# Transformer layer with stick-breaking and forgetting attention, gated mixing and convolutional feed-forward

A Trainium2 kernel in raw Bass, and a series of changes to it. Each change is traced through the code, then its result is given.

The kernel runs as phases of per-engine instruction streams, ordered against each other within a phase by counting semaphores. In the attention phase iteration i handles two heads of the stick-breaking branch in slots 0 to 15 and two heads of the forgetting branch in slots 16 to 31, one block of 128 queries to a slot. TensorE writes `scores[n % 2]`, and ScalarE and VectorE make weights from it in the tile `prob[b]`. From four slots later each pair of blocks is turned through `turn_ps`, split into `pth` and `ptl`, and accumulated in `pv`; ScalarE copies part of `pv` to `otmp`, VectorE adds the rest into `ost`, and the sync engine stores it. At the start `prob[5]`, `prob[6]` and `prob[7]` also hold the forget-gate scan until `cum_stored` shows that it is in DRAM.

## The inputs

The reference program's inputs, by name, type and shape:

~~~text
x: float32 [1, 1024, 1024]
g_mix: float32 [1, 1024]
w_in: float32 [1, 1024, 5128]
b_forget: float32 [1, 8]
b_gate: float32 [1, 2048]
g_q: float32 [1, 64]
g_k: float32 [1, 64]
w_o_sb: float32 [1, 512, 1024]
w_o_fox: float32 [1, 512, 1024]
w_out: float32 [1, 1024, 1024]
g_ffn: float32 [1, 1024]
w_up: float32 [1, 1024, 5632]
conv_w: float32 [1, 3, 5632]
conv_b: float32 [1, 5632]
w_down: float32 [1, 2816, 1024]
~~~

## The kernel

This version passes the check below. Parts that the changes do not touch are left out, as marked.

~~~python
from contextlib import ExitStack
import concourse.bass as bass
from concourse import mybir
F32 = mybir.dt.float32
F32R = mybir.dt.float32r
ALU = mybir.AluOpType
ACT = mybir.ActivationFunctionType
P = 128
S = 1024
D = 1024
H = 8
HD = 64
FF = 2816
EPS = 1e-6
NEG = -1e30
KT = D // P
TB = S // P
HALF = 512
FT = FF // P
PAIRS = H // 2
OFF_FOX = 3 * H * HD
OFF_FORGET = 2 * OFF_FOX
OFF_GATE = OFF_FORGET + H
SB, FX = 0, 1
def after(eng, sem, value):
    if isinstance(value, int) and value <= 0:
        return
    eng.wait_ge(sem, value)
BLOCKS = 4 * TB
SLOTS = BLOCKS + 4
CHUNK_MMS = 3 * KT
CHUNKS = [dict(target=(FX, SB)[k // 6], c=k % 6, start=3 * k, slots=3 if k < 11 else 2) for k in range(12)]
def block_of(n):
    return n // TB, n % TB, (n // TB) % 2, n // (2 * TB)
def chunk_at(n):
    for k in CHUNKS:
        if 0 <= n - k["start"] < k["slots"]:
            per = CHUNK_MMS // k["slots"]
            return k["target"], k["c"], per * (n - k["start"]), per * (n - k["start"] + 1)
    return None
def copied_at(n):
    for k in CHUNKS:
        if n == k["start"] + k["slots"]:
            return k["target"], k["c"]
    return None
def make_schedule(last):
    groups, aux, e, g = [[] for _ in range(SLOTS)], [None] * SLOTS, 0, 0
    for n in range(SLOTS):
        k = n - n % 2
        if k >= 4:
            q = (k - 4) // 2
            p = q % (TB // 2)
            mine = range(p + 1)
            split = (p + 2) // 2
            for j in (mine[:split] if n % 2 == 0 else mine[split:]):
                groups[n].append(dict(e=e, g=g, q=q, p=p, j=j, unit=(2 * q) // TB))
                e, g = e + 1, g + 1
        done = copied_at(n)
        if done and (done[1] >= 4 or done[0] == FX) and not (last and done[0] == SB):
            aux[n] = dict(e=e, c=done[1], target=done[0])
            e += 1
    return groups, aux, e, g
SCHEDULES = {last: make_schedule(last) for last in (False, True)}
EVENTS, NGROUPS = SCHEDULES[False][2:]
assert EVENTS % 2 == 0 and NGROUPS % 2 == 0
PRO_EVENTS = 2
def v_event(aux, target, c):
    return next(a["e"] for a in aux if a and a["target"] == target and a["c"] == c)
def last_event_of_pair(groups, q):
    return max(g["e"] for gs in groups for g in gs if g["q"] == q)
def last_group_of_pair(groups, q):
    return max(g["g"] for gs in groups for g in gs if g["q"] == q)
def build(nc, x, g_mix, w_in, b_forget, b_gate, g_q, g_k, w_o_sb, w_o_fox, w_out, g_ffn, w_up,
          conv_w, conv_b, w_down, out):
    o_dram = nc.dram_tensor("attn_out_t", (2 * PAIRS * P, S), F32, kind="Internal").ap()
    cum_dram = nc.dram_tensor("neg_cum_forget", (H, S), F32, kind="Internal").ap()
    x2_dram = nc.dram_tensor("mid_residual", (S, D), F32, kind="Internal").ap()
# ... lines 78 to 81 left out
    with ExitStack() as whole:
        def maker(ctx):
            def sb(name, shape, dt=F32):
                return ctx.enter_context(nc.sbuf_tensor(name, shape, dt))
            def ps(name, shape=(P, S)):
                return ctx.enter_context(nc.psum_tensor(name, list(shape), F32))
            def sem(name):
                return ctx.enter_context(nc.semaphore(name))
# ... lines 90 to 105 left out
        with ExitStack() as ctx:
# ... lines 107 to 125 left out
            def _(sp):
                def load(t, j):
                    after(sp, xn_done, t - 1)
                    sp.dma_start(xt[j][:], x[0, bass.ds(t * P, P), :]).then_inc(x_in[j], 16)
                load(0, 0)
                sp.dma_start(gain[:], g_mix.to_broadcast([P, D])).then_inc(gain_in, 16)
                load(1, 1)
                for c in range(3):
                    sp.dma_start(rows[0:2 * FT, c, :], conv_w[0, c].rearrange("(a b) -> a b", b=P)).then_inc(consts_in, 16)
                sp.dma_start(rows[0:2 * FT, 3, :], conv_b[0].rearrange("(a b) -> a b", b=P)).then_inc(consts_in, 16)
                sp.dma_start(rows[0:16, 4, :], b_gate[0].rearrange("(a b) -> a b", b=P)).then_inc(consts_in, 16)
                with nc.allow_non_contiguous_dma(reason="a few gains, one to a partition"):
                    for half in range(2):
                        for c, g in ((0, g_q), (1, g_k)):
                            sp.dma_start(gqk[HD * half:HD * half + HD, c:c + 1], g.rearrange("a b -> b a")).then_inc(small_in, 16)
                    sp.dma_start(bfc[:], b_forget.rearrange("a b -> b a")).then_inc(small_in, 16)
                with sp.Fori(1, TB // 2) as i:
                    for j in range(2):
                        load(2 * i + j, j)
            @block.gpsimd
            def _(pool):
                pool.memset(ident[:], 0.0).then_inc(const0, 1)
                pool.memset(mask_f[:], 0.0).then_inc(const0, 1)
                pool.memset(zero[:], 0.0)
                pool.memset(head_ones[:], 0.0).then_inc(const0, 1)
                pool.wait_ge(const0, 3)
                pool.affine_select(out=ident[:], in_=ident[:], compare_op=ALU.not_equal, fill=1.0,
                                   base=0, pattern=[[-1, P]], channel_multiplier=1).then_inc(const1, 1)
                pool.affine_select(out=mask_f[:, SB, :], in_=mask_f[:, SB, :], compare_op=ALU.is_gt, fill=NEG,
                                   base=0, pattern=[[-1, P]], channel_multiplier=1).then_inc(const1, 1)
                pool.affine_select(out=mask_f[:, FX, :], in_=mask_f[:, FX, :], compare_op=ALU.is_ge, fill=NEG,
                                   base=0, pattern=[[-1, P]], channel_multiplier=1).then_inc(const1, 1)
                for half in range(2):
                    pool.wait_ge(const1, 3 + half)
                    r = slice(HD * half, HD * half + HD)
                    pool.memset(head_ones[r, r], 1.0).then_inc(const1, 1)
                pool.wait_ge(const1, 5)
                pool.tensor_copy(maskr[:], mask_f[:]).then_inc(const2, 1)
                pool.tensor_copy(identr[:], ident[:]).then_inc(const2, 1)
            @block.scalar
            def _(act):
# ... lines 167 to 173 left out
                def high(t, j):
                    act.wait_ge(tr_done, t + 1)
                    act.activation(hTh[:, :, bass.ds(t * P, P)], turned[j][:].rearrange("p (k t) -> p k t", k=KT), ACT.Copy).then_inc(hi_done, 1)
                act.wait_ge(eps_set, 1)
                stats(0, 0)
# ... lines 179 to 187 left out
            def _(dve):
                dve.memset(eps_t[:], EPS).then_inc(eps_set, 1)
                dve.wait_ge(gain_in, 16)
                def norm(t, j):
# ... lines 192 to 195 left out
                    dve.scalar_tensor_tensor(out=xn[j][:], in0=xt[j][:], scalar=stat[:, 2, j:j + 1], in1=gain[:],
                                             op0=ALU.mult, op1=ALU.mult).then_inc(xn_done, 1)
                def low(t, j):
                    dve.wait_ge(hi_done, t + 1)
# ... lines 200 to 212 left out
                dve.wait_ge(small_in, 80)
                dve.tensor_scalar(gqk[:, 2:3], gqk[:, 0:1], HD ** -0.5, None, ALU.mult).then_inc(gq_done, 1)
            @block.tensor
            def _(pe):
# ... lines 217 to 234 left out
        with ExitStack() as ctx:
# ... lines 236 to 275 left out
            def ordinal(i, target, c):
                return 8 + 12 * i + c + (6 if target == SB else 0)
            def qk_ordinal(i, target, c):
                return 4 + 8 * i + c + (4 if target == SB else 0)
            @block.sync
            def _(sp):
                def load(w, slot, col):
                    after(sp, w_low, w - 1)
                    sp.dma_start(raw[slot][:], win_v[:, :, bass.ds(col, P)]).then_inc(raw_in[slot], 16)
                def double_k(br, f):
                    sp.wait_ge(qk_low, f + 1)
                    sp.wait_ge(qk_high, f + 1)
                    for t in (kh, kl):
                        sp.dma_start(t[br][0][HD:P, :].bitcast(F32), t[br][0][0:HD, :].bitcast(F32)).then_inc(k_doubled[br], 16)
                        sp.dma_start(t[br][1][0:HD, :].bitcast(F32), t[br][1][HD:P, :].bitcast(F32)).then_inc(k_doubled[br], 16)
                def store(i, br):
                    sp.wait_ge(o_done, 16 * i + 8 * (br + 1))
                    sp.dma_start(o_dram[bass.ds((i + PAIRS * br) * P, P), :], ost[:]).then_inc(o_stored, 16)
                load(0, 0, OFF_FORGET)
                load(1, 1, 0)
                load(2, 0, H * HD)
                load(3, 1, 2 * H * HD)
                load(4, 0, OFF_FOX)
                load(5, 1, OFF_FOX + H * HD)
                sp.wait_ge(fgd, 4)
                sp.dma_start(cum_dram[:, :], prob[7][0:H, :]).then_inc(cum_stored, 16)
                double_k(SB, 3)
                sp.wait_ge(cum_stored, 16)
                def iteration(i, last):
                    w = 4 + 6 * i
                    load(w + 2, 0, OFF_FOX + 2 * H * HD + i * P)
                    after(sp, fx_w, 16 * i)
                    for h in range(2):
                        sp.dma_start(cumf[h][:], cum_dram[bass.ds(2 * i + h, 1), :].to_broadcast([P, S])).then_inc(cum_in, 16)
                    if not last:
                        load(w + 3, 1, (i + 1) * P)
                        load(w + 4, 0, H * HD + (i + 1) * P)
                    double_k(FX, qk_ordinal(i, FX, 3))
                    if not last:
                        load(w + 5, 1, 2 * H * HD + (i + 1) * P)
                    store(i, SB)
                    if not last:
                        load(w + 6, 0, OFF_FOX + (i + 1) * P)
                        load(w + 7, 1, OFF_FOX + H * HD + (i + 1) * P)
                        double_k(SB, qk_ordinal(i, SB, 3))
                    store(i, FX)
                with sp.Fori(0, PAIRS - 1) as i:
                    iteration(i, False)
                iteration(PAIRS - 1, True)
                sp.wait_ge(o_stored, 16 * 2 * PAIRS)
            @block.gpsimd
            def _(pool):
                def split(w, turn, slot):
                    pool.wait_ge(raw_in[slot], 16 * turn + 16)
                    after(pool, proj_done, 2 * w - 2)
                    pool.tensor_tensor(wh[slot][:], raw[slot][:], zero3, ALU.add).then_inc(w_high, 1)
                    pool.wait_ge(w_high, w + 1)
                    pool.tensor_tensor(wl[slot][:], raw[slot][:], wh[slot][:].bitcast(F32), ALU.subtract).then_inc(w_low, 1)
                for w in range(4):
                    split(w, w // 2, w % 2)
                with pool.Fori(0, PAIRS - 1) as i:
                    for c in range(6):
                        split(4 + 6 * i + c, 2 + 3 * i + c // 2, c % 2)
                for c in range(3):
                    i = PAIRS - 1
                    split(4 + 6 * i + c, 2 + 3 * i + c // 2, c % 2)
            @block.tensor
            def _(pe):
# ... lines 344 to 369 left out
                def iteration(i, last):
                    groups, aux = SCHEDULES[last][:2]
                    pending = None
                    def weigh(g):
# ... lines 374 to 379 left out
                        for kb in range(2):
                            for pt in (pth, ptl):
                                first = g["j"] == 0 and kb == 0 and pt is pth
                                final = diag and kb == 1 and pt is ptl
                                if diag and kb == 1:
                                    mm = pe.matmul(pv[:, P:2 * P], v[br][:, 2 * g["j"] + kb, h, :],
                                                   pt[slot][:, 2 * P:3 * P], start=False, stop=final)
                                else:
                                    mm = pe.matmul(pv[:, 0:2 * P], v[br][:, 2 * g["j"] + kb, h, :],
                                                   pt[slot][:, 2 * P * kb:2 * P * kb + 2 * P], start=first, stop=False)
                        mm.then_inc(pv_done, 1)
                    def score(n):
                        if n < BLOCKS:
                            unit, b, h, br = block_of(n)
                            if b == 0 and h == 0:
                                if br == SB:
                                    pe.wait_ge(qk_low, 8 * i + 4)
                                    pe.wait_ge(qk_high, 8 * i + 4)
                                else:
                                    pe.wait_ge(qk_low, qk_ordinal(i, FX, 3) + 1)
                                    pe.wait_ge(qk_high, qk_ordinal(i, FX, 3) + 1)
                                pe.wait_ge(k_doubled[br], 64 * i + 64)
                            after(pe, score_used, BLOCKS * i + max(n - 1, 0))
                            width = P * (b + 1)
                            for c0 in range(0, width, HALF):
                                c1 = min(c0 + HALF, width)
                                o = scores[n % 2]
                                q_t = qs[br][h][:, b * P:(b + 1) * P]
                                pe.matmul(o[:, c0:c1], q_t, kh[br][h][:, c0:c1], start=True, stop=False)
                                mm = pe.matmul(o[:, c0:c1], q_t, kl[br][h][:, c0:c1], start=False, stop=(c1 < width))
                            mm = pe.matmul(o[:, width - P:width], identr[:], maskr[:, br, :], start=False, stop=True)
                            mm.then_inc(scored, 1)
# ... lines 412 to 417 left out
                    for n in range(SLOTS):
# ... lines 419 to 421 left out
                        for g in groups[n]:
# ... lines 423 to 425 left out
                            else:
                                pe.wait_ge(fx_w, 16 * i + blk - 15)
                            turn_free(g["e"], i)
                            o, col = turn_ps[g["e"] % 2], 0
# ... lines 430 to 446 left out
                            turn_free(a["e"], i)
                            if a["c"] >= 4:
                                turn_v(ordinal(i, a["target"], a["c"]), a["e"])
                            else:
                                pe.wait_ge(squared, 4 * i + a["c"] + 1)
                                pe.matmul(turn_ps[a["e"] % 2][:], head_ones[:], sqt[:], start=True, stop=True).then_inc(turned, 1)
                    weigh(pending)
                with pe.Fori(0, PAIRS - 1) as i:
                    iteration(i, False)
                iteration(PAIRS - 1, True)
            @block.scalar
            def _(act):
                act.preload_act_table_set("natural_log_exp_and_others")
                act.wait_ge(eps_set, 1)
                def stage_copy(k, c, scale, qk_before, e_before):
                    act.wait_ge(proj_done, k + 1)
                    if c in (0, 5):
                        after(act, turned, e_before)
                    else:
                        after(act, qk_low, qk_before)
                        after(act, qk_high, qk_before)
                    act.activation(stage[:], proj[:], ACT.Copy, scale=scale).then_inc(staged, 1)
                def split_high(target, c, ordi):
                    t = slice(HALF * (c % 2), HALF * (c % 2) + HALF)
                    dst = qs[target] if c < 2 else kh[target]
                    act.activation(dst[0][0:HD, t], stage[0:HD, :], ACT.Copy)
                    act.activation(dst[1][HD:P, t], stage[HD:P, :], ACT.Copy).then_inc(qk_high, 1)
                def v_high(target, c, e):
                    dst = v[target][:, 4 * (c % 2):4 * (c % 2) + 4, :, 0:HD]
# ... lines 476 to 478 left out
                for c in range(2):
                    t = slice(HALF * c, HALF * c + HALF)
                    act.wait_ge(proj_done, c + 1)
                    act.activation(prob[6][0:H, 0:HALF] if c == 0 else prob[5][0:H, 0:HALF], proj[0:H, :], ACT.Identity, bias=bfc[:, 0:1]).then_inc(staged, 1)
                act.wait_ge(staged, 2)
                for c in range(2):
                    xg = prob[6][0:H, 0:HALF] if c == 0 else prob[5][0:H, 0:HALF]
                    act.activation(prob[7][0:H, HALF * c:HALF * c + HALF], xg, ACT.Abs).then_inc(fg, 1)
                act.wait_ge(fg, 2)
                act.activation(prob[7][0:H, :], prob[7][0:H, :], ACT.Exp, scale=-1.0).then_inc(fg, 1)
                act.wait_ge(fg, 3)
                act.activation(prob[7][0:H, :], prob[7][0:H, :], ACT.Ln, bias=1.0).then_inc(fg, 1)
                for c in range(6):
                    k = 2 + c
# ... lines 493 to 497 left out
                        act.wait_ge(turned, c - 4 + 1)
                        v_high(SB, c, c - 4)
                def iteration(i, last):
                    groups, aux = SCHEDULES[last][:2]
                    e0 = PRO_EVENTS + EVENTS * i
                    def group_high(g):
                        w = (4 if g["j"] < g["p"] else 3) * P
                        act.wait_ge(turned, e0 + g["e"] + 1)
                        after(act, pv_done, NGROUPS * i + max(g["g"] - 1, 0))
                        act.activation(pth[g["g"] % 2][:, 0:w], turn_ps[g["e"] % 2][:, 0:w], ACT.Copy).then_inc(turned_h, 1)
                    for n in range(SLOTS + 1):
                        gs = groups[n] if n < SLOTS else []
                        copied = copied_at(n)
                        if copied and not (last and copied[0] == SB):
                            target, c = copied
                            k = ordinal(i, target, c)
                            e_before = 0
                            if c == 5:
                                e_before = e0 + v_event(aux, target, 4) + 1
                            elif c == 0:
                                if target == FX:
                                    e_before = e0
                                else:
                                    e_before = e0 + v_event(aux, FX, 5) + 1
                            stage_copy(k, c, HD ** -0.5 if (target == SB and c < 2) else 1.0,
                                       qk_ordinal(i, target, min(c, 4)), e_before)
                        if n >= 6 and n % 2 == 0:
                            q = (n - 6) // 2
                            h = (2 * q // TB) % 2
                            act.wait_ge(pv_done, NGROUPS * i + last_group_of_pair(groups, q) + 1)
                            after(act, o_done, 16 * i + max(q - 1, 0))
                            src, dst = (slice(HD, P), slice(0, HD)) if h == 0 else (slice(0, HD), slice(HD, P))
                            act.activation(otmp[q % 2][dst, :], pv[src, 0:2 * P], ACT.Copy).then_inc(half_out, 1)
                        if copied and copied[0] == FX and copied[1] < 4:
                            act.wait_ge(staged, ordinal(i, *copied) + 1)
# ... lines 533 to 537 left out
                        if fin and fin[0] == FX and fin[1] < 4:
                            act.wait_ge(turned, e0 + fin_e + 1)
                            act.activation(sqt[:], turn_ps[fin_e % 2][:], ACT.Ln, scale=1.0 / HD, bias=eps_t[:, 0:1]).then_inc(turned_h, 1)
                            act.wait_ge(turned_h, e0 + fin_e + 1)
                            act.activation(sqt[:], sqt[:], ACT.Exp, scale=-0.5).then_inc(inv_rms, 1)
                        if fin and fin[1] >= 4:
                            act.wait_ge(turned, e0 + fin_e + 1)
                            after(act, pv_done, NGROUPS * i + (0 if fin[0] == FX else NGROUPS // 2))
                            v_high(fin[0], fin[1], fin_e)
                        if n < BLOCKS:
                            unit, b, h, br = block_of(n)
                        if gs:
                            group_high(gs[0])
                        if n < 2 * TB:
                            pr, s = prob[b], scores[n % 2]
                            act.wait_ge(scored, BLOCKS * i + n + 1)
                            after(act, turned, e0 + (last_event_of_pair(groups, n // 2 - 4) + 1 if n >= TB else 0))
                            if n == 5:
                                act.wait_ge(cum_stored, 16)
                            act.activation(pr[:], s[:, 0:P * (b + 1)], ACT.Abs).then_inc(absd, 1)
                            act.wait_ge(absd, 16 * i + n + 1)
                            act.activation(pr[:], pr[:], ACT.Exp, scale=-1.0).then_inc(expd, 1)
                            for g in gs[1:]:
                                group_high(g)
                            act.wait_ge(expd, 16 * i + n + 1)
                            act.activation(pr[:], pr[:], ACT.Ln, bias=1.0).then_inc(lned, 1)
                        else:
                            for g in gs[1:]:
                                group_high(g)
                        if 1 <= n <= 2 * TB:
                            pb = prob[(n - 1) % TB]
                            act.wait_ge(score_used, BLOCKS * i + n)
                            act.activation(pb[:], pb[:], ACT.Exp).then_inc(sb_w, 1)
                        if 2 * TB <= n < BLOCKS:
                            act.wait_ge(score_used, BLOCKS * i + n + 1)
                            act.activation(prob[b][:], prob[b][:], ACT.Exp, scale=-1.0, bias=row_max[:, n:n + 1],
                                           accum_out=den[:, n:n + 1]).then_inc(fx_exp, 1)
                        if fin:
                            target, c = fin
                            if c < 4:
                                if c == 0:
                                    after(act, scored, BLOCKS * i + (0 if target == FX else 16))
                                if target == FX:
# ... lines 581 to 588 left out
            def _(dve):
# ... lines 590 to 604 left out
                for c in range(2):
                    xg = prob[6][0:H, 0:HALF] if c == 0 else prob[5][0:H, 0:HALF]
                    dve.wait_ge(fg, 2)
                    dve.tensor_scalar(xg, xg, 0.0, None, ALU.min).then_inc(fgd, 1)
                dve.wait_ge(fg, 4)
                dve.wait_ge(fgd, 2)
                dve.tensor_tensor_scan(prob[7][0:H, 0:HALF], prob[7][0:H, 0:HALF], prob[6][0:H, 0:HALF], 0.0, ALU.add, ALU.subtract).then_inc(fgd, 1)
                dve.wait_ge(fgd, 3)
                dve.tensor_tensor_scan(prob[7][0:H, HALF:S], prob[7][0:H, HALF:S], prob[5][0:H, 0:HALF], prob[7][0:H, HALF - 1:HALF], ALU.add, ALU.subtract).then_inc(fgd, 1)
                for c in range(6):
                    if c < 4:
# ... lines 616 to 620 left out
                def iteration(i, last):
                    groups, aux = SCHEDULES[last][:2]
                    e0 = PRO_EVENTS + EVENTS * i
                    def group_low(g):
                        w = (4 if g["j"] < g["p"] else 3) * P
                        dve.wait_ge(turned_h, e0 + g["e"] + 1)
                        dve.tensor_tensor(ptl[g["g"] % 2][:, 0:w], turn_ps[g["e"] % 2][:, 0:w],
                                          pth[g["g"] % 2][:, 0:w].bitcast(F32), ALU.subtract).then_inc(turned_l, 1)
                    for n in range(SLOTS + 1):
                        gs = groups[n] if n < SLOTS else []
                        if n >= 6 and n % 2 == 0:
                            q = (n - 6) // 2
                            h, br, p = (2 * q // TB) % 2, q // 8, q % (TB // 2)
                            r = slice(0, HD) if h == 0 else slice(HD, P)
                            dve.wait_ge(half_out, 16 * i + q + 1)
                            if q % 8 == 0:
                                after(dve, o_stored, 32 * i + 16 * br)
                            dve.tensor_tensor(ost[r, 2 * P * p:2 * P * (p + 1)], pv[r, 0:2 * P], otmp[q % 2][r, :], ALU.add).then_inc(o_done, 1)
                        if n < BLOCKS:
                            unit, b, h, br = block_of(n)
                        if 2 * TB < n <= BLOCKS:
                            m = n - 1
                            f = m - 2 * TB
                            dve.wait_ge(fx_exp, 16 * i + f + 1)
                            dve.reciprocal(rden[:, m:m + 1], den[:, m:m + 1]).then_inc(inv_den, 1)
                            dve.wait_ge(inv_den, 16 * i + f + 1)
                            dve.tensor_scalar(prob[m % TB][:], prob[m % TB][:], rden[:, m:m + 1], None, ALU.mult).then_inc(fx_w, 1)
                        fin = copied_at(n - 1) if n else None
                        if fin and last and fin[0] == SB:
                            fin = None
                        fin_e = aux[n - 1]["e"] if fin and aux[n - 1] else None
                        def finish_aux():
                            if not fin:
                                return
                            target, c = fin
                            if c >= 4:
                                dve.wait_ge(turned_h, e0 + fin_e + 1)
                                v_low(target, c, fin_e)
                            elif target == FX:
                                dve.wait_ge(inv_rms, 4 * i + c + 1)
                                dve.scalar_tensor_tensor(out=stage[:], in0=stage[:], scalar=gqk[:, 2:3] if c < 2 else gqk[:, 1:2],
                                                         in1=sqt[:], op0=ALU.mult, op1=ALU.mult).then_inc(turned_l, 1)
                        finish_aux()
                        if gs:
                            group_low(gs[0])
                        if n < 2 * TB:
                            pr, s, w = prob[b], scores[n % 2], P * (b + 1)
                            dve.wait_ge(lned, 16 * i + n + 1)
                            dve.scalar_tensor_tensor(out=pr[:], in0=s[:, 0:w], scalar=0.0, in1=pr[:], op0=ALU.max, op1=ALU.add).then_inc(summed, 1)
                            for g in gs[1:]:
                                group_low(g)
                            dve.wait_ge(summed, 16 * i + n + 1)
                            dve.tensor_tensor_scan(pr[:, ::-1], pr[:, ::-1], pr[:, ::-1], 0.0, ALU.add, ALU.bypass).then_inc(scanned, 1)
                            dve.wait_ge(scanned, 16 * i + n + 1)
                            dve.tensor_tensor(pr[:], s[:, 0:w], pr[:], ALU.subtract).then_inc(score_used, 1)
                        elif n < BLOCKS:
                            w = P * (b + 1)
                            dve.wait_ge(scored, BLOCKS * i + n + 1)
                            dve.wait_ge(turned, e0 + last_event_of_pair(groups, n // 2 - 4) + 1)
                            if b == 0 and h == 0:
                                dve.wait_ge(cum_in, 32 * i + 32)
                            dve.memset(tick[:, n:n + 1], 0.0)
                            dve.tensor_tensor_reduce(out=prob[b][:], in0=scores[n % 2][:, 0:w], in1=cumf[h][:, 0:w], scale=-1.0,
                                                     scalar=3.0e38, op0=ALU.add, op1=ALU.min,
                                                     accum_out=row_max[:, n:n + 1]).then_inc(score_used, 1)
                            for g in gs[1:]:
                                group_low(g)
                        else:
                            for g in gs[1:]:
                                group_low(g)
                        if fin and fin[1] < 4:
                            dve.wait_ge(qk_high, qk_ordinal(i, *fin) + 1)
                            split_low(*fin)
                with dve.Fori(0, PAIRS - 1) as i:
                    iteration(i, False)
                iteration(PAIRS - 1, True)
        mixing = whole.enter_context(ExitStack())
        sbm, _, _ = maker(mixing)
        mix = sbm("mix", [P, KT, S])
        with ExitStack() as ctx:
            sb, ps, sem = maker(ctx)
# ... lines 702 to 742 left out
            def _(pool):
                def split(m, i, j, t):
                    w, slot = 3 * m + t, (3 * j + t) % 2
                    count = {0: {(0, 0): 1, (0, 2): 3, (1, 1): 4}, 1: {(0, 1): 1, (1, 0): 2, (1, 2): 4}}[slot][(j, t)]
                    pool.wait_ge(raw_in[slot], 16 * (4 * i + count))
                    after(pool, w_used, w - 1)
                    pool.tensor_tensor(wh[slot][:], raw[slot][:], zero3, ALU.add).then_inc(w_high, 1)
                    pool.wait_ge(w_high, w + 1)
                    pool.tensor_tensor(wl[slot][:], raw[slot][:], wh[slot][:].bitcast(F32), ALU.subtract).then_inc(w_low, 1)
                for t in range(6):
                    split(t // 3, 0, t // 3, t % 3)
                with pool.Fori(1, KT // 2) as i:
                    for t in range(6):
                        split(2 * i + t // 3, i, t // 3, t % 3)
# ... lines 757 to 786 left out
            def _(act):
                for k in range(KT):
                    act.wait_ge(o_in[k % 2], 16 * (k // 2) + 16)
                    act.activation(oh[:, k, :], sig[k % 2][:], ACT.Copy).then_inc(o_high, 1)
                def output_tile(m):
                    for b in range(2):
                        act.wait_ge(w_used, 3 * m + b + 1)
                        if isinstance(m, int) and m == 0:
                            act.wait_ge(o_low, KT)
                        after(act, mixed, m)
                        act.activation(sig[b][:], gate_ps[b][:], ACT.Sigmoid,
                                       bias=cols[:, 4, bass.ds(m + b * KT, 1)]).then_inc(sig_done, 1)
                output_tile(0)
                with act.Fori(1, KT) as m:
                    output_tile(m)
            @block.vector
            def _(dve):
                for k in range(KT):
                    dve.wait_ge(o_high, k + 1)
                    dve.tensor_tensor(ol[:, k, :], sig[k % 2][:], oh[:, k, :].bitcast(F32), ALU.subtract).then_inc(o_low, 1)
                def output_tile(m):
                    dve.wait_ge(w_used, 3 * m + 3)
                    for b in range(2):
                        dve.wait_ge(sig_done, 2 * m + b + 1)
                        dve.tensor_tensor(sig[b][:], sig[b][:], y_ps[b][:], ALU.mult).then_inc(mulled, 1)
                    dve.wait_ge(mulled, 2 * m + 2)
                    dve.tensor_tensor(mix[:, bass.ds(m, 1), :].rearrange("p a b -> p (a b)"), sig[0][:], sig[1][:], ALU.add).then_inc(mixed, 1)
                with dve.Fori(0, KT) as m:
                    output_tile(m)
        with ExitStack() as ctx:
# ... lines 817 to 893 left out
            def _(act):
                for k in range(KT):
                    act.wait_ge(w_in_s[k % 2], 16 * (k // 2) + 16)
                    act.activation(woh[:, k, :], xn[k % 2][:], ACT.Copy).then_inc(w_high, 1)
                    if k < 2:
                        act.activation(mh[k][:], mix[:, :, k * P:(k + 1) * P], ACT.Copy).then_inc(m_high, 1)
                act.wait_ge(eps_set, 1)
                act.wait_ge(w_low, KT)
# ... lines 902 to 908 left out
                def mix_high(t, j):
                    act.wait_ge(proj_done, t - 1)
                    act.activation(mh[j][:], mix[:, :, bass.ds(t * P, P)], ACT.Copy).then_inc(m_high, 1)
                def high(t, j):
                    act.wait_ge(tr_done, t + 1)
                    act.activation(hTh[:, :, bass.ds(t * P, P)], turned[j][:].rearrange("p (k t) -> p k t", k=KT), ACT.Copy).then_inc(hi_done, 1)
                stats(0, 0)
                mix_high(2, 0)
# ... lines 917 to 932 left out
            def _(dve):
# ... lines 934 to 941 left out
                def norm(t, j, turn):
                    dve.wait_ge(proj_done, t + 1)
                    dve.wait_ge(x_in[j], 16 * turn + 16)
                    dve.tensor_tensor(xt[j][:], proj[j][:], xt[j][:], ALU.add).then_inc(x2_done, 1)
                    dve.wait_ge(root_done, t + 1)
                    after(dve, xn_done, t - 1)
                    dve.reciprocal(stat[:, 2, j:j + 1], stat[:, 1, j:j + 1]).then_inc(inv_done, 1)
                    dve.wait_ge(inv_done, t + 1)
                    dve.scalar_tensor_tensor(out=xn[j][:], in0=xt[j][:], scalar=stat[:, 2, j:j + 1], in1=gain[:],
                                             op0=ALU.mult, op1=ALU.mult).then_inc(xn_done, 1)
                def mix_low(t, j):
                    dve.wait_ge(m_high, t + 1)
                    dve.tensor_tensor(ml[j][:], mix[:, :, bass.ds(t * P, P)], mh[j][:].bitcast(F32), ALU.subtract).then_inc(m_low, 1)
# ... lines 955 to 978 left out
        with ExitStack() as ctx:
# ... lines 980 to 990 left out
            def _(sp):
                for c in range(2):
                    sp.dma_start(raw[c][:], wup_v[:, :, c * FF:c * FF + P]).then_inc(raw_in[c], 16)
                with sp.Fori(1, FT) as f:
                    for c in range(2):
                        sp.wait_ge(w_low, 2 * f + c - 1)
                        sp.dma_start(raw[c][:], wup_v[:, :, bass.ds(f * P + c * FF, P)]).then_inc(raw_in[c], 16)
            @block.gpsimd
            def _(pool):
                with pool.Fori(0, FT) as f:
                    for c in range(2):
                        pool.wait_ge(w_high, 2 * f + c + 1)
                        pool.tensor_tensor(wl[c][:], raw[c][:], wh[c][:].bitcast(F32), ALU.subtract).then_inc(w_low, 1)
            @block.tensor
            def _(pe):
                def tile(f, j):
                    for c in range(2):
                        pe.wait_ge(w_low, 2 * f + c + 1)
                        after(pe, tap0, 2 * f + c - 3)
                        for kt in range(KT):
                            for stat_, mov in ((wh, hTh), (wh, hTl), (wl, hTh)):
                                for h in range(2):
                                    mm = pe.matmul(u_ps[j][c][:, HALF * h:HALF * h + HALF], stat_[c][:, kt, :],
                                                   mov[:, kt, HALF * h:HALF * h + HALF],
                                                   start=(kt == 0 and stat_ is wh and mov is hTh),
                                                   stop=(kt == KT - 1 and stat_ is wl))
                        mm.then_inc(u_done, 1)
                tile(0, 0)
                tile(1, 1)
                with pe.Fori(1, FT // 2) as i:
                    tile(2 * i, 0)
                    tile(2 * i + 1, 1)
            @block.scalar
            def _(act):
                def w_split(f, c):
                    act.wait_ge(raw_in[c], 16 * f + 16)
                    after(act, u_done, 2 * f + c - 1)
                    act.activation(wh[c][:], raw[c][:], ACT.Copy).then_inc(w_high, 1)
                def evacuate(f, j, c):
                    act.wait_ge(u_done, 2 * f + c + 1)
# ... lines 1031 to 1054 left out
            def _(dve):
                def tile(f, j):
                    for c in range(2):
                        dve.wait_ge(tap2, 2 * f + c + 1)
                        dve.scalar_tensor_tensor(out=u[j][c][:, 1:S], in0=u_ps[j][c][:, 0:S - 1], scalar=cols[:, 1, bass.ds(f + c * FT, 1)],
                                                 in1=u[j][c][:, 1:S], op0=ALU.mult, op1=ALU.add).then_inc(tap1, 1)
                        dve.wait_ge(tap1, 2 * f + c + 1)
                        dve.scalar_tensor_tensor(out=u[j][c][:, 2:S], in0=u_ps[j][c][:, 0:S - 2], scalar=cols[:, 0, bass.ds(f + c * FT, 1)],
                                                 in1=u[j][c][:, 2:S], op0=ALU.mult, op1=ALU.add).then_inc(tap0, 1)
                    dve.wait_ge(silu_done, f + 1)
                    dve.wait_ge(tap0, 2 * f + 2)
                    dve.tensor_tensor(act_t[:, bass.ds(f, 1), :].rearrange("p a b -> p (a b)"), u[j][0][:], u[j][1][:], ALU.mult).then_inc(act_done, 1)
                with dve.Fori(0, FT // 2) as i:
                    tile(2 * i, 0)
                    tile(2 * i + 1, 1)
        with ExitStack() as ctx:
# ... lines 1071 to 1083 left out
            QT = HALF // P
            @block.sync
            def _(sp):
                for half in range(2):
                    for j in range(2):
                        after(sp, w_low, j - 1 + half * FT)
                        sp.dma_start(raw[j][:], w_down[0, j * P:(j + 1) * P, :]).then_inc(raw_in[j], 16)
                    with sp.Fori(1, FT // 2) as i:
                        for j in range(2):
                            sp.wait_ge(w_low, 2 * i + j - 1 + half * FT)
                            sp.dma_start(raw[j][:], w_down[0, bass.ds((2 * i + j) * P, P), :]).then_inc(raw_in[j], 16)
            @block.gpsimd
            def _(pool):
                for half in range(2):
                    for t in range(QT):
                        if half:
                            pool.wait_ge(stored[t], 16)
                        pool.dma_start(x2[t][:], x2_dram[(QT * half + t) * P:(QT * half + t + 1) * P, :]).then_inc(x2_in[t], 16)
                    with pool.Fori(0, FT // 2) as i:
                        for j in range(2):
                            g = 2 * i + j + half * FT
                            pool.wait_ge(w_high, g + 1)
                            pool.tensor_tensor(wl[j][:], raw[j][:], wh[j][:].bitcast(F32), ALU.subtract).then_inc(w_low, 1)
            @block.tensor
            def _(pe):
                def step(half, f, j, first, last):
# ... lines 1110 to 1112 left out
                    for t in range(QT):
                        if first and half:
                            pe.wait_ge(summed, t + 1)
                        for stat_, mov in ((ah, wh), (ah, wl), (al, wh)):
                            for c in range(2):
# ... lines 1118 to 1130 left out
            def _(act):
                def step(half, f, j, turn):
                    g = half * FT + f
                    act.wait_ge(raw_in[j], 16 * turn + 16)
                    after(act, used, g - 1)
                    act.activation(wh[j][:], raw[j][:], ACT.Copy).then_inc(w_high, 1)
                    act.activation(ah[j][:], act_t[:, bass.ds(f, 1), HALF * half:HALF * half + HALF].rearrange("p a b -> p (a b)"),
                                   ACT.Copy).then_inc(a_high, 1)
                def out_store(half, t):
                    act.wait_ge(summed, QT * half + t + 1)
                    act.dma_start(out[0, (QT * half + t) * P:(QT * half + t + 1) * P, :], x2[t][:]).then_inc(stored[t], 16)
                step(0, 0, 0, 0)
# ... lines 1143 to 1177 left out
_INS = ["x", "g_mix", "w_in", "b_forget", "b_gate", "g_q", "g_k", "w_o_sb", "w_o_fox", "w_out",
        "g_ffn", "w_up", "conv_w", "conv_b", "w_down"]
def kernel(**inputs):
# ... lines 1181 to 1185 left out
    for name in _INS:
        a = np.ascontiguousarray(inputs[name])
        arrays[f"in_{name}"] = a
        args.append(nc.dram_tensor(f"in_{name}", a.shape, mybir.dt.from_np(a.dtype), kind="ExternalInput").ap())
    out = nc.dram_tensor("out", (1, S, D), F32, kind="ExternalOutput").ap()
# ... lines 1191 to 1194 left out
~~~

## The check

Each version is built for the chip and then run in the instruction-level simulator with its race detector on. The run must end, and the outputs must be finite and agree with the reference within bounds. A version can fail by a data race (a PSUM bank conflict among them), a semaphore race, a deadlock, NaN or inf, wrong values, a read of memory that it has not written, or a refusal by the build. The simulator fills memory that was never written with NaN and refuses most reads of bytes that still belong to an earlier tile.

## Change 1, to the kernel above

~~~diff
--- before.py
+++ after.py
@@ -27,11 +27,12 @@
         return
     eng.wait_ge(sem, value)
 BLOCKS = 4 * TB
+PAIR_ORDER = (0, 3, 1, 2)
 SLOTS = BLOCKS + 4
 CHUNK_MMS = 3 * KT
 CHUNKS = [dict(target=(FX, SB)[k // 6], c=k % 6, start=3 * k, slots=3 if k < 11 else 2) for k in range(12)]
 def block_of(n):
-    return n // TB, n % TB, (n // TB) % 2, n // (2 * TB)
+    return n // TB, 2 * PAIR_ORDER[n % TB // 2] + n % 2, (n // TB) % 2, n // (2 * TB)
 def chunk_at(n):
     for k in CHUNKS:
         if 0 <= n - k["start"] < k["slots"]:
@@ -49,7 +50,7 @@
         k = n - n % 2
         if k >= 4:
             q = (k - 4) // 2
-            p = q % (TB // 2)
+            p = PAIR_ORDER[q % (TB // 2)]
             mine = range(p + 1)
             split = (p + 2) // 2
             for j in (mine[:split] if n % 2 == 0 else mine[split:]):
@@ -391,7 +392,7 @@
                     def score(n):
                         if n < BLOCKS:
                             unit, b, h, br = block_of(n)
-                            if b == 0 and h == 0:
+                            if n % (2 * TB) == 0:
                                 if br == SB:
                                     pe.wait_ge(qk_low, 8 * i + 4)
                                     pe.wait_ge(qk_high, 8 * i + 4)
@@ -552,7 +553,7 @@
                             pr, s = prob[b], scores[n % 2]
                             act.wait_ge(scored, BLOCKS * i + n + 1)
                             after(act, turned, e0 + (last_event_of_pair(groups, n // 2 - 4) + 1 if n >= TB else 0))
-                            if n == 5:
+                            if n == 2 * min(PAIR_ORDER.index(3), PAIR_ORDER.index(2)):
                                 act.wait_ge(cum_stored, 16)
                             act.activation(pr[:], s[:, 0:P * (b + 1)], ACT.Abs).then_inc(absd, 1)
                             act.wait_ge(absd, 16 * i + n + 1)
@@ -630,7 +631,7 @@
                         gs = groups[n] if n < SLOTS else []
                         if n >= 6 and n % 2 == 0:
                             q = (n - 6) // 2
-                            h, br, p = (2 * q // TB) % 2, q // 8, q % (TB // 2)
+                            h, br, p = (2 * q // TB) % 2, q // 8, PAIR_ORDER[q % (TB // 2)]
                             r = slice(0, HD) if h == 0 else slice(HD, P)
                             dve.wait_ge(half_out, 16 * i + q + 1)
                             if q % 8 == 0:
@@ -644,7 +645,8 @@
                             dve.wait_ge(fx_exp, 16 * i + f + 1)
                             dve.reciprocal(rden[:, m:m + 1], den[:, m:m + 1]).then_inc(inv_den, 1)
                             dve.wait_ge(inv_den, 16 * i + f + 1)
-                            dve.tensor_scalar(prob[m % TB][:], prob[m % TB][:], rden[:, m:m + 1], None, ALU.mult).then_inc(fx_w, 1)
+                            pb = prob[block_of(m)[1]]
+                            dve.tensor_scalar(pb[:], pb[:], rden[:, m:m + 1], None, ALU.mult).then_inc(fx_w, 1)
                         fin = copied_at(n - 1) if n else None
                         if fin and last and fin[0] == SB:
                             fin = None
@@ -677,7 +679,7 @@
                             w = P * (b + 1)
                             dve.wait_ge(scored, BLOCKS * i + n + 1)
                             dve.wait_ge(turned, e0 + last_event_of_pair(groups, n // 2 - 4) + 1)
-                            if b == 0 and h == 0:
+                            if n == 2 * TB:
                                 dve.wait_ge(cum_in, 32 * i + 32)
                             dve.memset(tick[:, n:n + 1], 0.0)
                             dve.tensor_tensor_reduce(out=prob[b][:], in0=scores[n % 2][:, 0:w], in1=cumf[h][:, 0:w], scale=-1.0,
~~~

The change visits block pairs in the order (0, 3, 1, 2) through block_of, make_schedule and the `ost` columns, and indexes the `fx_w` scaling by block_of. Two things are to be checked: whether the `fx_w` scaling acts on the tile whose `den` column it uses, and whether the `sb_w` exponential on `prob[(n - 1) % TB]` acts on the tile that `score_used` has just released.

In slot n of the forgetting branch ScalarE's Exp acts on `prob[b]`, with b from block_of(n), and accumulates into `den[:, n:n + 1]`. One slot later VectorE sets m = n - 1, waits for `fx_exp`, inverts column m, waits for `inv_den` and multiplies `prob[block_of(m)[1]]`. Tile and column both belong to slot m: m = 18 gives block 6 and column 18. This place holds.

For the `sb_w` exponential, slots 0 to 7 hold blocks 0, 1, 6, 7, 2, 3, 4, 5. `pb = prob[(n - 1) % TB]` agrees at n = 1 and n = 2, where it names `prob[0]` and `prob[1]`. At n = 3 the wait is for `score_used` at 3, raised by slot 2's subtraction into `prob[6]`, yet the index gives `prob[2]`. The first other write of `prob[2]` is the Abs of slot 4, later on the same ScalarE queue, and the printed prologue writes only `prob[5]`, `prob[6]` and `prob[7]`. The Exp in slot 3 reads memory that was never written.

Verdict: it reads memory that it has not written, or goes out of bounds.

Result: the version read memory that it had not written, or went out of bounds.

~~~text
RuntimeError: Attempt to read data for sbuf tensor prob2 (id: 47) accessed memory that's uninitialized
~~~

## Change 2, to the kernel above

~~~diff
--- before.py
+++ after.py
@@ -27,6 +27,7 @@
         return
     eng.wait_ge(sem, value)
 BLOCKS = 4 * TB
+PAIR_ORDER = (0, 3, 1, 2)
 SLOTS = BLOCKS + 4
 CHUNK_MMS = 3 * KT
 CHUNKS = [dict(target=(FX, SB)[k // 6], c=k % 6, start=3 * k, slots=3 if k < 11 else 2) for k in range(12)]
@@ -391,7 +392,7 @@
                     def score(n):
                         if n < BLOCKS:
                             unit, b, h, br = block_of(n)
-                            if b == 0 and h == 0:
+                            if n % (2 * TB) == 0:
                                 if br == SB:
                                     pe.wait_ge(qk_low, 8 * i + 4)
                                     pe.wait_ge(qk_high, 8 * i + 4)
@@ -552,7 +553,7 @@
                             pr, s = prob[b], scores[n % 2]
                             act.wait_ge(scored, BLOCKS * i + n + 1)
                             after(act, turned, e0 + (last_event_of_pair(groups, n // 2 - 4) + 1 if n >= TB else 0))
-                            if n == 5:
+                            if n == 2 * min(PAIR_ORDER.index(3), PAIR_ORDER.index(2)):
                                 act.wait_ge(cum_stored, 16)
                             act.activation(pr[:], s[:, 0:P * (b + 1)], ACT.Abs).then_inc(absd, 1)
                             act.wait_ge(absd, 16 * i + n + 1)
@@ -565,7 +566,7 @@
                             for g in gs[1:]:
                                 group_high(g)
                         if 1 <= n <= 2 * TB:
-                            pb = prob[(n - 1) % TB]
+                            pb = prob[block_of(n - 1)[1]]
                             act.wait_ge(score_used, BLOCKS * i + n)
                             act.activation(pb[:], pb[:], ACT.Exp).then_inc(sb_w, 1)
                         if 2 * TB <= n < BLOCKS:
@@ -630,7 +631,7 @@
                         gs = groups[n] if n < SLOTS else []
                         if n >= 6 and n % 2 == 0:
                             q = (n - 6) // 2
-                            h, br, p = (2 * q // TB) % 2, q // 8, q % (TB // 2)
+                            h, br, p = (2 * q // TB) % 2, q // 8, PAIR_ORDER[q % (TB // 2)]
                             r = slice(0, HD) if h == 0 else slice(HD, P)
                             dve.wait_ge(half_out, 16 * i + q + 1)
                             if q % 8 == 0:
@@ -644,7 +645,8 @@
                             dve.wait_ge(fx_exp, 16 * i + f + 1)
                             dve.reciprocal(rden[:, m:m + 1], den[:, m:m + 1]).then_inc(inv_den, 1)
                             dve.wait_ge(inv_den, 16 * i + f + 1)
-                            dve.tensor_scalar(prob[m % TB][:], prob[m % TB][:], rden[:, m:m + 1], None, ALU.mult).then_inc(fx_w, 1)
+                            pb = prob[block_of(m)[1]]
+                            dve.tensor_scalar(pb[:], pb[:], rden[:, m:m + 1], None, ALU.mult).then_inc(fx_w, 1)
                         fin = copied_at(n - 1) if n else None
                         if fin and last and fin[0] == SB:
                             fin = None
@@ -677,7 +679,7 @@
                             w = P * (b + 1)
                             dve.wait_ge(scored, BLOCKS * i + n + 1)
                             dve.wait_ge(turned, e0 + last_event_of_pair(groups, n // 2 - 4) + 1)
-                            if b == 0 and h == 0:
+                            if n == 2 * TB:
                                 dve.wait_ge(cum_in, 32 * i + 32)
                             dve.memset(tick[:, n:n + 1], 0.0)
                             dve.tensor_tensor_reduce(out=prob[b][:], in0=scores[n % 2][:, 0:w], in1=cumf[h][:, 0:w], scale=-1.0,
~~~

The change defines PAIR_ORDER = (0, 3, 1, 2), uses it for the `ost` columns and the `cum_stored` slot, and takes some `prob` indices from block_of. Two things are to be checked: whether the `ost` columns chosen for q are those of the pair that make_schedule accumulates in `pv`, and whether the `cum_stored` wait precedes the first overwrite of `prob[5]`, `prob[6]` and `prob[7]`.

block_of still returns `n % TB` and make_schedule still sets `p = q % (TB // 2)`, so pairs q = 0, 1, 2, 3 of a unit accumulate in `pv` the tokens 0–255, 256–511, 512–767 and 768–1023. VectorE now takes `p = PAIR_ORDER[q % (TB // 2)]`, which is 0, 3, 1, 2, and adds into `ost[r, 2 * P * p:2 * P * (p + 1)]`. Pair 1 lands in columns 768–1023, pair 2 in 256–511 and pair 3 in 512–767. Each column range is still written once and `o_done` counts as it did, so nothing races and nothing is left unwritten. Three quarters of the tokens carry other tokens' attention, for every head of both branches.

The `cum_stored` test is n == 2 * min(1, 3) = 2. Blocks still follow slots, so `prob[5]`, `prob[6]` and `prob[7]` are first overwritten in slots 5, 6 and 7, behind that wait. The store it waits for is issued before `double_k(SB, 3)`, whose copies slot 0's scoring already needs, so the wait ends. The outputs are finite and wrong.

Verdict: it gives wrong values.

Result: the version gave wrong values.

~~~text
output 0 (1, 1024, 1024): relative error 6.769e-01 (under 2e-2 is asked for); farthest at (0, 832, 59): 1.3824453353881836 for -3.9432177543640137
~~~

## Change 3, to the kernel above

~~~diff
--- before.py
+++ after.py
@@ -27,11 +27,12 @@
         return
     eng.wait_ge(sem, value)
 BLOCKS = 4 * TB
+PAIR_ORDER = (0, 3, 1, 2)
 SLOTS = BLOCKS + 4
 CHUNK_MMS = 3 * KT
 CHUNKS = [dict(target=(FX, SB)[k // 6], c=k % 6, start=3 * k, slots=3 if k < 11 else 2) for k in range(12)]
 def block_of(n):
-    return n // TB, n % TB, (n // TB) % 2, n // (2 * TB)
+    return n // TB, 2 * PAIR_ORDER[n % TB // 2] + n % 2, (n // TB) % 2, n // (2 * TB)
 def chunk_at(n):
     for k in CHUNKS:
         if 0 <= n - k["start"] < k["slots"]:
@@ -49,7 +50,7 @@
         k = n - n % 2
         if k >= 4:
             q = (k - 4) // 2
-            p = q % (TB // 2)
+            p = PAIR_ORDER[q % (TB // 2)]
             mine = range(p + 1)
             split = (p + 2) // 2
             for j in (mine[:split] if n % 2 == 0 else mine[split:]):
@@ -391,7 +392,7 @@
                     def score(n):
                         if n < BLOCKS:
                             unit, b, h, br = block_of(n)
-                            if b == 0 and h == 0:
+                            if n % (2 * TB) == 0:
                                 if br == SB:
                                     pe.wait_ge(qk_low, 8 * i + 4)
                                     pe.wait_ge(qk_high, 8 * i + 4)
@@ -552,7 +553,7 @@
                             pr, s = prob[b], scores[n % 2]
                             act.wait_ge(scored, BLOCKS * i + n + 1)
                             after(act, turned, e0 + (last_event_of_pair(groups, n // 2 - 4) + 1 if n >= TB else 0))
-                            if n == 5:
+                            if n == 2 * min(PAIR_ORDER.index(3), PAIR_ORDER.index(2)):
                                 act.wait_ge(cum_stored, 16)
                             act.activation(pr[:], s[:, 0:P * (b + 1)], ACT.Abs).then_inc(absd, 1)
                             act.wait_ge(absd, 16 * i + n + 1)
@@ -565,7 +566,7 @@
                             for g in gs[1:]:
                                 group_high(g)
                         if 1 <= n <= 2 * TB:
-                            pb = prob[(n - 1) % TB]
+                            pb = prob[block_of(n - 1)[1]]
                             act.wait_ge(score_used, BLOCKS * i + n)
                             act.activation(pb[:], pb[:], ACT.Exp).then_inc(sb_w, 1)
                         if 2 * TB <= n < BLOCKS:
@@ -630,7 +631,7 @@
                         gs = groups[n] if n < SLOTS else []
                         if n >= 6 and n % 2 == 0:
                             q = (n - 6) // 2
-                            h, br, p = (2 * q // TB) % 2, q // 8, q % (TB // 2)
+                            h, br, p = (2 * q // TB) % 2, q // 8, PAIR_ORDER[q % (TB // 2)]
                             r = slice(0, HD) if h == 0 else slice(HD, P)
                             dve.wait_ge(half_out, 16 * i + q + 1)
                             if q % 8 == 0:
@@ -644,7 +645,8 @@
                             dve.wait_ge(fx_exp, 16 * i + f + 1)
                             dve.reciprocal(rden[:, m:m + 1], den[:, m:m + 1]).then_inc(inv_den, 1)
                             dve.wait_ge(inv_den, 16 * i + f + 1)
-                            dve.tensor_scalar(prob[m % TB][:], prob[m % TB][:], rden[:, m:m + 1], None, ALU.mult).then_inc(fx_w, 1)
+                            pb = prob[block_of(m)[1]]
+                            dve.tensor_scalar(pb[:], pb[:], rden[:, m:m + 1], None, ALU.mult).then_inc(fx_w, 1)
                         fin = copied_at(n - 1) if n else None
                         if fin and last and fin[0] == SB:
                             fin = None
@@ -667,10 +669,13 @@
                             pr, s, w = prob[b], scores[n % 2], P * (b + 1)
                             dve.wait_ge(lned, 16 * i + n + 1)
                             dve.scalar_tensor_tensor(out=pr[:], in0=s[:, 0:w], scalar=0.0, in1=pr[:], op0=ALU.max, op1=ALU.add).then_inc(summed, 1)
+                            finish_aux()
+                            if gs:
+                                group_low(gs[0])
+                            dve.wait_ge(summed, 16 * i + n + 1)
+                            dve.tensor_tensor_scan(pr[:, ::-1], pr[:, ::-1], pr[:, ::-1], 0.0, ALU.add, ALU.bypass).then_inc(scanned, 1)
                             for g in gs[1:]:
                                 group_low(g)
-                            dve.wait_ge(summed, 16 * i + n + 1)
-                            dve.tensor_tensor_scan(pr[:, ::-1], pr[:, ::-1], pr[:, ::-1], 0.0, ALU.add, ALU.bypass).then_inc(scanned, 1)
                             dve.wait_ge(scanned, 16 * i + n + 1)
                             dve.tensor_tensor(pr[:], s[:, 0:w], pr[:], ALU.subtract).then_inc(score_used, 1)
                         elif n < BLOCKS:
@@ -683,10 +688,11 @@
                             dve.tensor_tensor_reduce(out=prob[b][:], in0=scores[n % 2][:, 0:w], in1=cumf[h][:, 0:w], scale=-1.0,
                                                      scalar=3.0e38, op0=ALU.add, op1=ALU.min,
                                                      accum_out=row_max[:, n:n + 1]).then_inc(score_used, 1)
-                            for g in gs[1:]:
+                            finish_aux()
+                            for g in gs:
                                 group_low(g)
                         else:
-                            for g in gs[1:]:
+                            for g in gs:
                                 group_low(g)
                         if fin and fin[1] < 4:
                             dve.wait_ge(qk_high, qk_ordinal(i, *fin) + 1)
~~~

The change applies the pair order (0, 3, 1, 2) and places finish_aux and group_low calls after VectorE's first score instruction in each branch. Two things are to be checked: whether finish_aux and each group_low run exactly once per slot, so that `stage` is scaled once and `turned_l` counts events, and whether the waits on `lned`, `turned_h` and `scored` form no cycle in the resulting order.

Ahead of the branches VectorE's loop still has `finish_aux()` and `group_low(gs[0])`; the added calls stand inside the branches, so in slots below 32 both run twice. The first slot with work is n = 4, where `copied_at(3)` gives (FX, 0). The first finish_aux waits for `inv_rms` at 1 and scales `stage` in place. group_low and the `summed` instruction follow, and the second finish_aux waits for the same `inv_rms` value and reads `stage`. The waits between are for `turned_h` of event 1 and for `lned` of slot 4, ScalarE work that does not need the scaling; none asks for `turned_l`. The Trainium skill's page "VectorE: DVE Perf Modes" says the drain does not make a same-engine read-after-write safe, and that AWS's compiler treats one as needing a semaphore. No semaphore orders this read of `stage`, so it races with the first scaling. `stage` would also be scaled twice and `turned_l` raised twice for one event.

No cycle arises. The repeated calls wait for values already met in that slot, and the moved group_low calls need `turned_h` from copies that ScalarE issues before the Ln whose `lned` VectorE has already awaited.

Verdict: it fails with a data race.

Result: the version failed with a data race.

~~~text
RaceCondition: Single-core race (core 0)
READ(stage) without proper synchronization with prior op WRITE(stage) which is DVE instruction #57, but this READ is only synchronized with DVE instructions through #55.
Prior Instruction I-4342 : DVE TensorScalarPtr wait:S[inv_rms]>=R[DVE_tmp_4339] out=[dt.float32@stage_set:[[512, 128], [1, 512]]] in=[dt.float32@stage_set:[[512, 128], [1, 512]], dt.float32@gqk_set+2:[[4, 128], [1, 1]], dt.float32@sqt_set:[[512, 128], [1, 512]]] op0=AluOpType.mult reverse0=False op1=AluOpType.mult reverse1=False apply_transpose=False is_tensor_scalar_addr=False is_scalar_tensor_tensor=True is_tensor_tensor_scan=False negate_second_output=False  update:S[turned_l]++1
[cut]
~~~

## Change 4, to the kernel above

~~~diff
--- before.py
+++ after.py
@@ -27,11 +27,12 @@
         return
     eng.wait_ge(sem, value)
 BLOCKS = 4 * TB
+PAIR_ORDER = (0, 3, 1, 2)
 SLOTS = BLOCKS + 4
 CHUNK_MMS = 3 * KT
 CHUNKS = [dict(target=(FX, SB)[k // 6], c=k % 6, start=3 * k, slots=3 if k < 11 else 2) for k in range(12)]
 def block_of(n):
-    return n // TB, n % TB, (n // TB) % 2, n // (2 * TB)
+    return n // TB, 2 * PAIR_ORDER[n % TB // 2] + n % 2, (n // TB) % 2, n // (2 * TB)
 def chunk_at(n):
     for k in CHUNKS:
         if 0 <= n - k["start"] < k["slots"]:
@@ -49,7 +50,7 @@
         k = n - n % 2
         if k >= 4:
             q = (k - 4) // 2
-            p = q % (TB // 2)
+            p = PAIR_ORDER[q % (TB // 2)]
             mine = range(p + 1)
             split = (p + 2) // 2
             for j in (mine[:split] if n % 2 == 0 else mine[split:]):
@@ -391,7 +392,7 @@
                     def score(n):
                         if n < BLOCKS:
                             unit, b, h, br = block_of(n)
-                            if b == 0 and h == 0:
+                            if n % (2 * TB) == 0:
                                 if br == SB:
                                     pe.wait_ge(qk_low, 8 * i + 4)
                                     pe.wait_ge(qk_high, 8 * i + 4)
@@ -552,7 +553,7 @@
                             pr, s = prob[b], scores[n % 2]
                             act.wait_ge(scored, BLOCKS * i + n + 1)
                             after(act, turned, e0 + (last_event_of_pair(groups, n // 2 - 4) + 1 if n >= TB else 0))
-                            if n == 5:
+                            if n == 2 * min(PAIR_ORDER.index(3), PAIR_ORDER.index(2)):
                                 act.wait_ge(cum_stored, 16)
                             act.activation(pr[:], s[:, 0:P * (b + 1)], ACT.Abs).then_inc(absd, 1)
                             act.wait_ge(absd, 16 * i + n + 1)
@@ -565,7 +566,7 @@
                             for g in gs[1:]:
                                 group_high(g)
                         if 1 <= n <= 2 * TB:
-                            pb = prob[(n - 1) % TB]
+                            pb = prob[block_of(n - 1)[1]]
                             act.wait_ge(score_used, BLOCKS * i + n)
                             act.activation(pb[:], pb[:], ACT.Exp).then_inc(sb_w, 1)
                         if 2 * TB <= n < BLOCKS:
@@ -630,7 +631,7 @@
                         gs = groups[n] if n < SLOTS else []
                         if n >= 6 and n % 2 == 0:
                             q = (n - 6) // 2
-                            h, br, p = (2 * q // TB) % 2, q // 8, q % (TB // 2)
+                            h, br, p = (2 * q // TB) % 2, q // 8, PAIR_ORDER[q % (TB // 2)]
                             r = slice(0, HD) if h == 0 else slice(HD, P)
                             dve.wait_ge(half_out, 16 * i + q + 1)
                             if q % 8 == 0:
@@ -644,7 +645,8 @@
                             dve.wait_ge(fx_exp, 16 * i + f + 1)
                             dve.reciprocal(rden[:, m:m + 1], den[:, m:m + 1]).then_inc(inv_den, 1)
                             dve.wait_ge(inv_den, 16 * i + f + 1)
-                            dve.tensor_scalar(prob[m % TB][:], prob[m % TB][:], rden[:, m:m + 1], None, ALU.mult).then_inc(fx_w, 1)
+                            pb = prob[block_of(m)[1]]
+                            dve.tensor_scalar(pb[:], pb[:], rden[:, m:m + 1], None, ALU.mult).then_inc(fx_w, 1)
                         fin = copied_at(n - 1) if n else None
                         if fin and last and fin[0] == SB:
                             fin = None
@@ -677,7 +679,7 @@
                             w = P * (b + 1)
                             dve.wait_ge(scored, BLOCKS * i + n + 1)
                             dve.wait_ge(turned, e0 + last_event_of_pair(groups, n // 2 - 4) + 1)
-                            if b == 0 and h == 0:
+                            if n == 2 * TB:
                                 dve.wait_ge(cum_in, 32 * i + 32)
                             dve.memset(tick[:, n:n + 1], 0.0)
                             dve.tensor_tensor_reduce(out=prob[b][:], in0=scores[n % 2][:, 0:w], in1=cumf[h][:, 0:w], scale=-1.0,
~~~

The change visits block pairs in the order (0, 3, 1, 2), taking block numbers, group pairs, `prob` tiles, `ost` columns and the `cum_stored` slot from PAIR_ORDER; two block tests become slot tests. Two things are to be checked: whether every access of `prob` on ScalarE and VectorE names the block that block_of gives for its slot, and whether the `turned` wait through last_event_of_pair covers the last reads of the tile being overwritten.

block_of maps the eight slots of a unit to blocks 0, 1, 6, 7, 2, 3, 4, 5. ScalarE's Abs, Exp and Ln, VectorE's sums, and the forgetting branch's tensor_tensor_reduce and Exp all use `prob[b]` with b from block_of(n). The two lines that look one slot back use `prob[block_of(n - 1)[1]]` and `prob[block_of(m)[1]]` with m = n - 1. At n = 3 the first names `prob[6]`, the tile slot 2 filled and `score_used` at 3 released. Each access names its slot's block.

Pair n // 2 - 4 lies four pairs back, at the same position of the preceding unit. block_of and make_schedule both index PAIR_ORDER by that position, so the tiles agree: slot 10 overwrites `prob[6]`, and pair 1 is blocks 6 and 7. Pair q's groups sit in slots 2q + 4 and 2q + 5, here 6 and 7, before slot 10. The wait for e0 plus the last event plus 1 covers their reads, since matmuls complete in program order. For n < 8 the wait for e0 = 2 + 48 * i covers every event of earlier iterations. The lines in which TensorE reads `prob` are left out and unchanged; each group hands them p, and the `ost` columns use the same p. The `cum_stored` test is n == 2, the slot of block 6, ahead of block 7 in slot 3 and block 5 in slot 7.

Verdict: it passes the check.

Result: the version passed the check.
